# A change to a kernel

A Trainium2 kernel in Tile. Each change is traced through the code before it is run; then its result is given, and at the end why.

## The inputs

From the reference program:

~~~python
D_MODEL = 1024
BATCH = 1
SEQ = 1024
DEPTH = 1
DEC_BATCH = 8
DEC_SEQ = 8
PAST_LEN = 2048
PAGE_SIZE = 128
N_HEADS = 8
QK_NOPE = 64
QK_ROPE = 32
V_DIM = 64
Q_LORA = 256
KV_LORA = 256
MLA_WIDTH = N_HEADS * V_DIM
ATTN_SCALE = 1.0 / math.sqrt(QK_NOPE + QK_ROPE)
ROPE_BASE = 10000.0
Q_BLOCK = 128
LRU_WIDTH = 512
LRU_BLOCKS = 8
LRU_BLOCK = LRU_WIDTH // LRU_BLOCKS
CONV_W = 4
LRU_C = 8.0
EPS = 1e-6
IN_WIDTHS = (Q_LORA, KV_LORA, QK_ROPE, MLA_WIDTH, LRU_WIDTH, LRU_WIDTH, D_MODEL, D_MODEL)
IN_COLS = sum(IN_WIDTHS)
kernel_name = 'hybrid_mla_rglru_decode_step'
~~~

The reference program's inputs, by name, type and shape:

~~~text
x_prompt: float32 [1, 1024, 1024]
x_sample: float32 [8, 8, 1024]
c_prompt: float32 [1, 1024]
c_sample: float32 [8, 1024]
cache_ckv: float32 [1, 160, 128, 256]
cache_kpe: float32 [1, 160, 128, 32]
state_conv: float32 [1, 8, 3, 512]
state_lru: float32 [1, 8, 512]
page_table: int32 [8, 16]
ada_w: float32 [1, 1024, 3072]
ada_b: float32 [1, 3072]
norm_w: float32 [1, 1024]
w_in: float32 [1, 1024, 4128]
q_norm_w: float32 [1, 256]
kv_norm_w: float32 [1, 256]
w_uq: float32 [1, 256, 8, 96]
w_uk: float32 [1, 256, 8, 64]
w_uv: float32 [1, 256, 8, 64]
conv_w: float32 [1, 4, 512]
conv_b: float32 [1, 512]
lru_wa: float32 [1, 8, 64, 64]
lru_ba: float32 [1, 512]
lru_wx: float32 [1, 8, 64, 64]
lru_bx: float32 [1, 512]
lru_lambda: float32 [1, 512]
w_oa: float32 [1, 512, 1024]
w_ob: float32 [1, 512, 1024]
w_out: float32 [1, 1024, 1024]
final_norm_w: float32 [1024]
~~~

## The kernel

This version passes the check below. Parts that the changes do not touch are left out, as marked.

~~~python
import math
from contextlib import ExitStack
import concourse.bass as bass
import concourse.tile as tile
from concourse import bass_utils, mybir
from concourse._compat import with_exitstack
from concourse.masks import make_identity
F32 = mybir.dt.float32
F32R = mybir.dt.float32r
BF16 = mybir.dt.bfloat16
I32 = mybir.dt.int32
AF = mybir.ActivationFunctionType
OP = mybir.AluOpType
AX = mybir.AxisListType
PSUM = bass.MemoryType.PSUM
P = 128
D = 1024
NP = 1024
NB, NT = 8, 8
NS = NB * NT
N = NP + NS
KC = D // P
H = 8
PAGES = 16
EPS = 1e-6
SCALE = 1.0 / math.sqrt(96.0)
NEG = -1e30
GRP = [(0, 364), (364, 362), (726, 362)]
NU = 3 + NP + NB * 11
NC = NU - 3
CGRP = [(0, 372), (372, 370), (742, 370)]
V_BSH, V_BSC, V_NW, V_QW, V_CW, V_CB, V_BA, V_BX, V_LAM, V_H0, V_ST = 0, 8, 16, 24, 26, 42, 46, 50, 54, 58, 90
V_ALL = V_ST + 4 * 24
C_SEL, C_SELP, C_SELS, C_SUB, C_ALL = 0, 16, 144, 208, 209
@with_exitstack
def trunk_step(ctx: ExitStack, tc: tile.TileContext, a, o):
    nc = tc.nc
    V, S, G, T = nc.vector, nc.scalar, nc.gpsimd, nc.tensor
    PACE = 7.1
    def f(ap):
        return ap.bitcast(F32)
    def split(hi, lo, src):
        S.copy(hi, src)
        V.tensor_tensor(lo, src, f(hi), OP.subtract)
    clk = [0.0]
    def cost(out):
        return max(0.03, 4.18e-4 * math.prod(out.shape[1:]))
    def mm(out, lhs, rhs, start, stop):
        clk[0] += cost(out)
        T.matmul(out, lhs, rhs, start=start, stop=stop)
    def tp(out, x, eye):
        clk[0] += cost(out)
        T.transpose(out, x, eye)
    def mm4(out, lhs, rhs, start, stop, beside=1):
        clk[0] += 4 * cost(out) / beside
        T.matmul(out, lhs, rhs, start=start, stop=stop)
    def mm3(out, lhs, rhs, start, stop):
        clk[0] += 3 * cost(out)
        T.matmul(out, lhs[0], rhs[0], start=start, stop=False)
        T.matmul(out, lhs[0], rhs[1], start=False, stop=False)
        T.matmul(out, lhs[1], rhs[0], start=False, stop=stop)
    def pool(stack, name, bufs=1, **kw):
        return stack.enter_context(tc.tile_pool(name=name, bufs=bufs, reuse_waits="tile", **kw))
    const = pool(ctx, "const")
    state = pool(ctx, "state", 4)
    dram = ctx.enter_context(tc.tile_pool(name="dram", bufs=1, space=bass.MemoryType.DRAM))
    g_dram = dram.tile([20, P, N], F32, name="g_dram")
    vec = const.tile([P, V_ALL], F32, name="vec")
    cst = const.tile([P, C_ALL], F32, name="cst")
    sgs = const.tile([P, D], F32, name="sgs")
# ... lines 71 to 74 left out
    ident = const.tile([P, P], F32, name="ident")
    make_identity(nc, ident)
    ident_b = const.tile([P, P], BF16, name="ident_b")
    V.tensor_copy(ident_b, ident)
    ident_r = const.tile([P, P], F32R, name="ident_r")
    V.tensor_copy(ident_r, ident)
    mneg = const.tile([P, P], BF16, name="mneg")
    V.memset(mneg, 0.0)
    G.affine_select(mneg, mneg, pattern=[[-1, P]], compare_op=OP.is_ge, fill=NEG, base=0, channel_multiplier=1)
    nhalf = const.tile([P, 1], F32, name="nhalf")
    V.memset(nhalf, -0.5)
    epst = const.tile([P, 1], F32, name="epst")
    V.memset(epst, EPS)
    ats = const.tile([P, 4, NS], F32, name="ats")
    def rms_pow(out, ss, width, tmp):
        n = out.shape[0]
        G.tensor_scalar(tmp, ss, 1.0 / width, EPS, OP.mult, OP.add)
        G.tensor_tensor(out, tmp, nhalf[:n], OP.pow)
    w_u0 = [state.tile([P, KC, P], F32R, name=f"wu{x}", tag="L") for x in "hl"]
    L = {c: state.tile([P, NU], F32, name=f"L{c}", tag="L") for c in (2, 3)}
    with ExitStack() as px_:
        hp = pool(px_, "hp", side="right")
        rk = hp.tile([P, 9, 64], F32, name="rk")
        kvw = hp.tile([P, 256], F32, name="kvw")
        sc = hp.tile([P, KC, 32], F32, name="sc")
        hs = hp.tile([P, KC, NS], F32, name="hs")
        wp_ctx = ExitStack()
        wp = pool(wp_ctx, "wp", 2, side="right")
        hh = [hp.tile([P, N], F32R, name=f"hh{k}") for k in range(KC)]
        hl = [hp.tile([P, N], F32R, name=f"hl{k}") for k in range(KC)]
        def weights(src, halves=(0, 1), w=None):
            w = w or [wp.tile([P, KC, P], F32R, name=f"w{x}") for x in ("hi", "lo")]
            for j in halves:
                raw = wp.tile([P, 512], F32, name="wraw", bufs=3)
                raw = raw.rearrange("p (k j) -> p k j", k=KC // 2)
                nc.sync.dma_start(raw, src[:, 4 * j:4 * j + 4])
                split(w[0][:, 4 * j:4 * j + 4], w[1][:, 4 * j:4 * j + 4], raw)
            return w
        def u_evac(c, ps, g):
            s, n = GRP[g]
            m = min(n, NP - s)
            S.copy(L[c][:, 3 + s:3 + s + m], ps[:, :m])
            if m < n:
                S.copy(L[c][:, 3 + NP:].rearrange("p (b t) -> p b t", b=NB)[:, :, 3:],
                       ps[:, m:n].rearrange("p (b t) -> p b t", b=NB))
        with ExitStack() as pb, tc.manual_schedule(engines={mybir.EngineType.PE}):
            p1 = pool(pb, "p1", 2)
            pj = pool(pb, "pj1", 4, space=PSUM)
            pt = pool(pb, "pt1", 2, space=PSUM)
            px = pool(pb, "px1", 2, space=PSUM)
            S.activation(sc, cT, AF.Sigmoid)
            V.tensor_tensor(sc, sc, cT, OP.mult)
            lam = vec[:, V_LAM:V_LAM + 4]
            sp = const.tile([P, 8], F32, name="sp")
            sw = const.tile([P, 6, 4], F32, name="sw")
            V.tensor_scalar(sw[:, 0], lam, -1.0, None, OP.mult)
            V.tensor_tensor(sw[:, 1], sw[:, 0], lam, OP.min)
            S.activation(sw[:, 2], sw[:, 1], AF.Exp)
            V.tensor_scalar(sw[:, 3], sw[:, 2], 2.0, None, OP.add)
            V.reciprocal(sw[:, 3], sw[:, 3])
            V.tensor_tensor(sw[:, 3], sw[:, 3], sw[:, 2], OP.mult)
            V.tensor_tensor(sw[:, 4], sw[:, 3], sw[:, 3], OP.mult)
            V.tensor_scalar(sw[:, 5], sw[:, 4], 1.0 / 19, None, OP.mult)
            for n in range(8, 0, -1):
                V.scalar_tensor_tensor(sw[:, 5], sw[:, 5], 1.0 / (2 * n + 1), sw[:, 4], OP.add, OP.mult)
            V.scalar_tensor_tensor(sw[:, 5], sw[:, 5], 1.0, sw[:, 3], OP.add, OP.mult)
# ... lines 141 to 144 left out
            bsc1 = p1.tile([P, 8], F32, name="bsc1", bufs=1)
            V.tensor_scalar(bsc1, vec[:, V_BSC:V_BSC + 8], 1.0, None, OP.add)
            aff = p1.tile([P, KC, 2, 16], F32, name="aff", bufs=1)
            xT = p1.tile([P, KC, N], F32, name="xT", bufs=1)
            def ada_load(k):
                aw = p1.tile([P, KC, 256], F32, name="aw", bufs=3)
                nc.sync.dma_start(aw, a["ada_ss"][k])
                return aw
            def ada_sum(aw):
                ps = px.tile([P, 256], F32, name="pada", tag="px")
                for j in range(KC):
                    t = j % 4
                    T.matmul(ps[32 * t:32 * t + 32, :], sc[:, j, :], aw[:, j, :], start=j < 4, stop=j >= 4)
                sa = p1.tile([P, 256], F32, name="sa")
                S.copy(sa, ps)
                return sa
            def ada_turn(k, sa):
                ps = px.tile([P, 2, 4, 32], F32, name="padt", tag="px")
                for j in range(2):
                    T.transpose(ps[:, j].rearrange("p t c -> p (t c)"), sa[:, j * P:(j + 1) * P], ident)
                s = p1.tile([P, 2, 9], F32, name="ads")
                V.tensor_reduce(s, ps.rearrange("p j t c -> p j c t")[:, :, 0:9, :], AX.X, OP.add)
                V.tensor_scalar(aff[:, k, 0, 0:9], s[:, 0, :], vec[:, V_BSH + k:V_BSH + k + 1], None, OP.add)
                V.tensor_scalar(aff[:, k, 1, 0:9], s[:, 1, :], bsc1[:, k:k + 1], vec[:, V_NW + k:V_NW + k + 1],
                                OP.add, OP.mult)
            xs = {}
            def x_load(i):
                n = P if i < 8 else NS
                if i == 6:
                    xs[6] = p1.tile([P, KC, 256], F32, name="aw", bufs=3).rearrange("p a b -> p (a b)")
                    xs[6], xs[7] = xs[6][:, :D], xs[6][:, D:]
                elif i != 7:
                    xs[i] = p1.tile([P, D], F32, name="x", bufs=6)
                nc.sync.dma_start(xs[i][:n], a["xp"][i * P:(i + 1) * P] if i < 8 else a["xs"])
            def x_norm(i):
                n, x = P if i < 8 else NS, xs[i]
                st = p1.tile([P, 4], F32, name="st", bufs=4)
                S.activation(L[3][:n, :D], x[:n], AF.Square, accum_out=st[:n, 0:1])
                rms_pow(st[:n, 2:3], st[:n, 0:1], D, st[:n, 1:2])
                G.tensor_scalar(L[2][:n, i % 2 * P:i % 2 * P + P], ident[:n], 0.0, st[:n, 2:3], OP.mult, OP.add)
            xps = {}
            def x_turn(i):
                n, x = P if i < 8 else NS, xs[i]
                for j in range(2):
                    ps, tag = ((pt, "pt"), (pj, "pj"), (pj, "pj"))[(2 * i + j) % 3]
                    ps = xps[i, j] = ps.tile([P, 4, P], F32, name="pxt", tag=tag)
                    for k in range(4):
                        T.transpose(ps[:, k, :n], x[:n, (4 * j + k) * P:(4 * j + k + 1) * P], ident[:n, :n])
            def x_scale(i):
                n = P if i < 8 else NS
                ps = px.tile([P, P], F32, name="prr", tag="px")
                T.transpose(ps[:, :n], L[2][:n, i % 2 * P:i % 2 * P + P], ident[:n, :n])
                rr = L[2][:, 2 * P + i % 2 * P:2 * P + i % 2 * P + n]
                S.copy(rr, ps[:, :n])
                for j in range(2):
                    V.tensor_tensor(xT[:, 4 * j:4 * j + 4, i * P:i * P + n], xps[i, j][:, :, :n],
                                    rr.rearrange("p t -> p () t").to_broadcast((P, 4, n)), OP.mult)
            def h_part(k, s, n):
                h = L[2 + k % 2][:, :N]
                m = min(s + n, NP)
                G.tensor_scalar(h[:, s:m], xT[:, k, s:m], aff[:, k, 1, 0:1], aff[:, k, 0, 0:1], OP.mult, OP.add)
                if s + n > NP:
                    h3 = hs[:, k].rearrange("p (b t) -> p b t", b=NB)
                    V.tensor_tensor(h3, xT[:, k, NP:].rearrange("p (b t) -> p b t", b=NB),
                                    aff[:, k, 1, 1:9].rearrange("p b -> p b ()").to_broadcast((P, NB, NT)), OP.mult)
                    V.tensor_tensor(h3, h3, aff[:, k, 0, 1:9].rearrange("p b -> p b ()").to_broadcast((P, NB, NT)),
                                    OP.add)
                    split(hh[k][:, NP:], hl[k][:, NP:], hs[:, k])
                split(hh[k][:, s:m], hl[k][:, s:m], h[:, s:m])
            pu = {}
            def u_part(k, c, g):
                s, n = GRP[g]
                if k == 0:
                    pu[c, g] = (pj if g < 2 else pt).tile([P, 512], F32, name=f"pu{c}{g}", tag="pj" if g < 2 else "pt")
                mm3(pu[c, g][:, :n], [w[:, k, :] for w in u01[c]], [hh[k][:, s:s + n], hl[k][:, s:s + n]],
                    k == 0, k == KC - 1)
            for i in range(8):
                x_load(i)
            for i in range(10):
                if i < 9:
                    x_norm(i)
                    x_turn(i)
                if i > 0:
                    x_scale(i - 1)
                if i == 0:
                    x_load(8)
                if i == 2:
                    aw = ada_load(0)
                if i == 3:
                    u01 = [weights(a["w_in"][c], (0,), (w_u0, None)[c]) for c in range(2)]
                    aw1 = ada_load(1)
                if i == 5:
                    sa = ada_sum(aw)
                if i == 6:
                    ada_turn(0, sa)
            aw = ada_load(2)
            h_part(0, *GRP[0])
            h_part(0, *GRP[1])
            h_part(0, *GRP[2])
            sa = ada_sum(aw1)
            for k in range(KC):
                if 0 < k and k + 2 < KC:
                    aw = ada_load(k + 2)
                if k == 0:
                    for c in range(2):
                        weights(a["w_in"][c], (1,), u01[c])
                if k == 3:
                    w_u2 = weights(a["w_in"][2])
                for g in range(3):
                    for c in range(2):
                        u_part(k, c, g)
                    if k + 1 < KC and g == 0:
                        ada_turn(k + 1, sa)
                        for j in range(3):
                            h_part(k + 1, *GRP[j])
                    if k + 2 < KC and g == 1:
                        sa = ada_sum(aw)
            for c in range(2):
                L[c] = state.tile([P, NU], F32, name=f"L{c}", tag="L")
                for g in range(3):
                    u_evac(c, pu[c, g], g)
        pj = pool(px_, "pj", 3, space=PSUM)
        pc = pool(px_, "pc", 5, space=PSUM)
        def bank(name, dtype=F32, shape=(P, 512)):
            return pc.tile(list(shape), dtype, name=name, tag="pc")
        def project(w, done, groups=GRP, beside=()):
            for g, (s, n) in enumerate(groups):
                ps = pj.tile([P, 512], F32, name="pj", tag="pj")
                for k in range(KC):
                    mm3(ps[:, :n], [x[:, k, :] for x in w], [hh[k][:, s:s + n], hl[k][:, s:s + n]],
                        k == 0, k == KC - 1)
                    if k == KC - 1:
                        done(g, s, n, ps)
                    yield
                next(beside, None)
        def gate_sums(k, q):
            aw = wp.tile([P, 512], F32, name="wraw", bufs=3)
            nc.sync.dma_start(aw.rearrange("p (k j) -> p k j", k=4), a["ada_g"][k, :, 4 * q:4 * q + 4])
            yield
            ps = pj.tile([P, P], F32, name="pada", tag="pj")
            for t in range(4):
                mm(ps[32 * t:32 * t + 32, :], sc[:, 4 * q + t, :], aw[:, P * t:P * t + P], start=True, stop=True)
            to = sgs[:, P * k:P * k + P]
            if q == 0:
                V.tensor_copy(to, ps)
            else:
                V.tensor_tensor(to, to, ps, OP.add)
            if k == 7 and q == 1:
                nc.sync.dma_start(sgs[9:10], a["gate_b"])
        def spill(c):
            def done(g, s, n, ps):
                ev = cc.tile([P, 364], F32, name="ev", bufs=2)
                (S.copy if g == 1 else V.tensor_copy)(ev[:, :n], ps[:, :n])
                nc.sync.dma_start(g_dram[c, :, s:s + n], ev[:, :n])
            return done
        def gate_lru(c):
            def done(g, s, n, ps):
                U = L[c]
                sg = cc.tile([P, 364], F32, name="ev", bufs=2)
                S.activation(sg[:, :n], ps[:, :n], AF.Tanh, scale=0.5)
                V.scalar_tensor_tensor(sg[:, :n], sg[:, :n], 1.0, ps[:, :n], OP.add, OP.mult)
                m = min(n, NP - s)
                V.scalar_tensor_tensor(U[:, s:s + m], sg[:, :m], 0.5, U[:, s:s + m], OP.mult, OP.mult)
                if m < n:
                    V.scalar_tensor_tensor(U[:, NP:N].rearrange("p (b t) -> p b t", b=NB),
                                           sg[:, m:n].rearrange("p (b t) -> p b t", b=NB), 0.5,
                                           U[:, NP + 3:NU].rearrange("p (b t) -> p b t", b=NB)[:, :, :8],
                                           OP.mult, OP.mult)
            return done
        tiles = [(c, lambda g, s, n, ps, c=c: u_evac(c, ps, g)) for c in (2, 3)]
# ... lines 315 to 317 left out
        def dense():
            w[0] = w_u2
            def beside(n):
                w[n + 1] = weights(a["w_in"][tiles[n + 1][0] if n + 1 < len(tiles) else 8])
                m = n - 2
                sums = gate_sums(m // 2, m % 2) if 0 <= m < 16 else iter(())
                next(sums, None)
                yield
                next(sums, None)
                yield
            for n, (_, done) in enumerate(tiles):
                yield from project(w[n], done, GRP, beside(n))
        dense_ = dense()
        STEP = 0.46
        def fill(us):
            n = math.ceil(us / STEP)
            for _ in range(n):
                next(dense_, None)
        with ExitStack() as pd:
            cc = pool(pd, "cc", side="right")
            smask = cc.tile([P, NB, 64], BF16, name="smask")
            nc.gpsimd.dma_start(smask, a["smask"])
            isel = cc.tile([P, P], BF16, name="isel")
            V.memset(isel, 0.0)
            V.tensor_copy(isel[0:64, 0:64], ident[0:64, 0:64])
            nc.sync.dma_start(rk, a["ropek"])
            nc.sync.dma_start(kvw, a["kvw"].to_broadcast((P, 256)))
            pt = cc.tile([P, NB], I32, name="pt")
            nc.sync.dma_start(pt, a["pt"])
            idx = cc.tile([P, 5, NB], I32, name="idx")
            V.tensor_scalar(idx[:, 4, :], pt, 8.0, cst[:, C_SUB:C_SUB + 1], OP.mult, OP.add)
            for j in range(4):
                V.tensor_scalar(idx[:, j, :], idx[:, 4, :], 4.0, float(j), OP.mult, OP.add)
            cnew = cc.tile([NS, 512], F32R, name="cnew")
            knew = cc.tile([NS, 64], F32R, name="knew")
            ctn = cc.tile([P, 2, 2, NS], F32R, name="ctn")
            ktn = cc.tile([P, NS], F32R, name="ktn")
            V.memset(f(ktn[64:128]), 0.0)
            qa = cc.tile([P, 2, H, NS], F32, name="qa")
            qr = cc.tile([P, H, NS], F32, name="qr")
            ol = cc.tile([P, 2, H, NS], F32, name="ol")
            kpn = []
            def kv_finish(i, m, ps, tmp_pool, ck_pool):
                tk = slice(i * P, i * P + m)
                sq = tmp_pool.tile([P, 256], F32, name="kvsq")
                st = tmp_pool.tile([P, 4], F32, name="kst", bufs=2)
                S.activation(sq[:m], ps[:m, :256], AF.Square, accum_out=st[:m, 0:1])
                rms_pow(st[:m, 2:3], st[:m, 0:1], 256, st[:m, 1:2])
                ck = ck_pool.tile([P, 256], F32, name="ck", bufs=1 if i == 7 else 2)
                kn = kpn[i // 4][:, i % 4, :] if i < 8 else tmp_pool.tile([P, 64], F32, name="kn")
                V.scalar_tensor_tensor(ck[:m], ps[:m, :256], st[:m, 2:3], kvw[:m], OP.mult, OP.mult)
                kp = tmp_pool.tile([P, 64], F32, name="kp", bufs=2)
# ... lines 370 to 378 left out
            def sample_queries(kq):
                ps = bank("pkvq")
                raws = {}
                for j in range(3):
                    raws[j] = kq.tile([P, 544], F32, name="kqr", bufs=3)
                    nc.sync.dma_start(raws[j], a["w_kvq"][j])
                yield 5.0
                for k in range(KC):
                    for j in range(k + 2, k + 3 if 0 < k < KC - 2 else 0):
                        raws[j] = kq.tile([P, 544], F32, name="kqr", bufs=3)
# ... lines 389 to 393 left out
                for q in range(2):
                    wq.append(kq.tile([P, 4, 2, P], F32, name=f"wq{q}"))
                    nc.sync.dma_start(wq[q], a["w_uq"][4 * q:4 * q + 4].rearrange("h p j c -> p h j c"))
                for j in range(2):
                    wk.append(kq.tile([64, H, P], F32, name=f"wk{j}"))
# ... lines 399 to 402 left out
                ql_ = kq.tile([NS, 256], F32, name="ql_")
                sq = kq.tile([P, 256], F32, name="kvsq")
                st = kq.tile([P, 4], F32, name="kst", bufs=2)
                S.copy(ql_, ps[NS:, :256])
                S.activation(sq[:NS], ql_, AF.Square, accum_out=st[:NS, 0:1])
                rms_pow(st[:NS, 2:3], st[:NS, 0:1], 256, st[:NS, 1:2])
                V.tensor_scalar(sq[:NS], ql_, st[:NS, 2:3], None, OP.mult)
                yield 7.0
                pt_ = bank("pkt", F32, (P, 2, P))
                for j in range(2):
                    tp(pt_[:, j, :NS], ck[:NS, j * P:(j + 1) * P], ident[:NS, :NS])
                split(ctn[:, 0], ctn[:, 1], pt_[:, 0:2, :NS])
                pk = bank("pkn", F32R, (P, P))
# ... lines 416 to 418 left out
                qln = kq.tile([P, 2, NS], F32, name="qln")
                for j in range(2):
                    tp(pt_[:, j, :NS], sq[:NS, j * P:(j + 1) * P], ident[:NS, :NS])
                    V.tensor_scalar(qln[:, j], pt_[:, j, :NS], vec[:, V_QW + j:V_QW + j + 1], None, OP.mult)
                yield 3.0
# ... lines 424 to 429 left out
                t1 = kq.tile([P, 2, 4, 32], F32, name="qt1")
                qt = kq.tile([P, 4, P], F32, name="qt")
# ... lines 432 to 437 left out
                qn = kq.tile([64, 2, 4, NS], F32, name="qn")
                ps = bank("pqa", F32, (P, 4, 2, NS))
                for h in range(4):
                    tp(ps[:, h].rearrange("p q t -> p (q t)"), qt[:, h, :], ident)
                ps = ps.rearrange("p h q t -> p q h t")
                S.copy(qn, ps[0:64])
# ... lines 444 to 452 left out
            def recurrence(p2):
                for c in range(4):
                    U = L[c]
# ... lines 456 to 459 left out
                    cv = p2.tile([P, 9, 3], F32, name="cv", bufs=2)
# ... lines 461 to 464 left out
                    uc = p2.tile([P, NU], F32, name="uc", bufs=2)
# ... lines 466 to 469 left out
                    for q in range(2):
                        raw = p2.tile([P, P], F32, name="gwr", bufs=2)
                        nc.sync.dma_start(raw, a["gate_w"][q, c])
                        w = [p2.tile([P, P], F32R, name=f"gw{x}", bufs=4) for x in "hl"]
# ... lines 474 to 476 left out
                    r = p2.tile([P, NU], F32, name="r")
                    gi = p2.tile([P, NU], F32, name="gi")
                    for s, n in CGRP:
                        uh = p2.tile([P, 372], F32R, name="uh", bufs=2)
                        ul = p2.tile([P, 372], F32R, name="ul", bufs=2)
# ... lines 482 to 490 left out
                    G.tensor_tensor(b, b, uc[:, :NC], OP.mult)
                    S.activation(uc[:, :NC], aa, AF.Square)
                    V.scalar_tensor_tensor(th, uc[:, :NC], 1.0, th, OP.add, OP.mult)
                    S.activation(th, th, AF.Sqrt)
# ... lines 495 to 498 left out
                    lo_ = p2.tile([P, 9], F32, name="lo", bufs=2)
# ... lines 500 to 503 left out
            def interleave(*streams):
                at, live = [0.0] * len(streams), list(streams)
                while any(live):
                    for i, x in enumerate(live):
                        if x and at[i] <= clk[0]:
                            wait = next(x, None)
                            if wait is None:
# ... lines 511 to 517 left out
            with ExitStack() as pq:
                kq = pool(pq, "kq")
                p2 = pool(pq, "p2")
                interleave(recurrence(p2), sample_queries(kq))
            with ExitStack() as pq:
                p4 = pool(pq, "p4")
                qp = [p4.tile([P, 2, 2, H, NT], F32R, name=f"qp{i}") for i in range(2)]
                for x in qp:
# ... lines 526 to 529 left out
                KEY = (0, 2, 1, 3)
# ... lines 531 to 533 left out
                def fetch(b, j):
                    if j == 0:
                        qab = p4.tile([P, 2, 2, H, NT], F32R, name="qab", bufs=2)
# ... lines 537 to 542 left out
                        kr = p4.tile([P, 16, 32], F32, name="kr", bufs=2)
                        nc.gpsimd.indirect_dma_start(kr.rearrange("p k r -> p (k r)"), None, kpe_rows,
                                                     bass.IndirectOffsetOnAxis(ap=idx[:, 4, b:b + 1], axis=0))
                        batch[b] = (qab, qpb, kr, p4.tile([64, 32], F32, name="sst", bufs=2), [])
# ... lines 547 to 549 left out
                    raw = p4.tile([P, 4, 256], F32, name="raw", bufs=2)
                    nc.gpsimd.indirect_dma_start(raw.rearrange("p k r -> p (k r)"), None, ckv_rows,
                                                 bass.IndirectOffsetOnAxis(ap=idx[:, j, b:b + 1], axis=0))
                    nat = p4.tile([P, 2, 4, 256], F32R, name="nat", bufs=2)
                    G.tensor_scalar(nat[:, 0], raw, 1.0, 0.0, OP.mult, OP.add)
                    V.tensor_tensor(nat[:, 1], raw, f(nat[:, 0]), OP.subtract)
                    kn = p4.tile([P, 4, 2, 32], F32R, name="skn", bufs=2)
                    split(kn[:, :, 0, :], kn[:, :, 1, :], kr[:, 4 * j:4 * j + 4])
                    return nat, kn
                def turn_keys(j, got):
# ... lines 560 to 563 left out
                    for i in range(2):
                        for r in range(2):
# ... lines 566 to 568 left out
                            t_ = p4.tile([P, 512], F32R, name="tt", bufs=6)
# ... lines 570 to 574 left out
                    kt_ = p4.tile([P, 256], F32R, name="skt", bufs=2)
                    S.copy(kt_, f(pt_).rearrange("p a b -> p (a b)"))
                    return tt, kt_
                def attend(b, j, got, turned):
# ... lines 579 to 590 left out
                    tmp = p4.tile([64, 512], F32, name="stmp")
                    S.copy(tmp[:, :n], ps[64:128, :n])
                    pr = p4.tile([64, 512], F32, name="spr", bufs=2)
                    V.tensor_tensor_reduce(pr[:, :n], ps[0:64, :n], tmp[:, :n], 1.0, NEG, OP.add, OP.max,
                                           accum_out=st[:, j:j + 1])
                    V.tensor_scalar(st[:, 16 + j:17 + j], st[:, j:j + 1], -SCALE, None, OP.mult)
                    S.activation(pr[:, :n], pr[:, :n], AF.Exp, bias=st[:, 16 + j:17 + j], scale=SCALE,
                                 accum_out=st[:, 8 + j:9 + j])
                    yield 3.0
                    m = P if j < 4 else NS
                    pt_ = bank("ptp", F32, (P, 4, 64))
                    for k in range(nt):
                        tp(pt_[:m, k, :], pr[:, k * P:k * P + m], ident[:64, :64])
                    pT = p4.tile([P, 4, P], F32R, name="spt", bufs=2)
                    split(pT[:m, :nt, :64], pT[:m, :nt, 64:], pt_[:m, :nt])
# ... lines 606 to 611 left out
                    t1 = p4.tile([64, 256], F32, name="so1")
                    S.copy(t1, po[64:128, :256])
                    oj = p4.tile([64, 256], F32, name="soj", bufs=6)
# ... lines 615 to 625 left out
                    acc = p4.tile([64, 256], F32, name="sacc")
# ... lines 627 to 631 left out
                    for i in range(2):
                        tp(pt_[:, i, :], acc[:, i * P:i * P + P], ident[:64, :64])
                    for i in range(2):
                        V.tensor_copy(bt(ol[:, i], b), pt_[:, i, :].rearrange("p (h t) -> p h t", h=H))
                def sample_attention():
# ... lines 637 to 640 left out
                    def advance():
                        for x in live:
                            if x[0] <= clk[0]:
                                wait = next(x[1], None)
                                if wait is None:
                                    live.remove(x)
                                else:
                                    x[0] = clk[0] + wait
                                return True
                        return False
                    for n, (b, j) in enumerate(todo):
# ... lines 652 to 660 left out
                        advance()
                        while clk[0] < begun + (PACE if j < 4 else PACE / 2) or len(live) > 2:
                            if not advance():
                                yield
# ... lines 665 to 671 left out
            with ExitStack() as pq:
                p5 = pool(pq, "p5")
                ols = [p5.tile([P, 2, H, NS], F32R, name=f"ols{x}") for x in "hl"]
                split(ols[0], ols[1], ol)
                wvs = []
                for q in range(2):
                    raw = p5.tile([P, 2, 256], F32, name="swvr", bufs=2)
                    nc.sync.dma_start(raw, a["w_uv"][q])
                    wvs.append([p5.tile([P, 2, 256], F32R, name=f"swv{x}{q}") for x in "hl"])
# ... lines 681 to 694 left out
        slab_ctx = ExitStack()
        slab = pool(slab_ctx, "slab")
        ct = [[slab.tile([P, N], F32R, name=f"ct{x}{j}", tag="lat", bufs=8) for x in "hl"] for j in range(2)]
        ql = [[slab.tile([P, N], F32R, name=f"ql{x}{j}", tag="lat", bufs=8) for x in "hl"] for j in range(2)]
        csr = slab.tile([P, NP], F32, name="csr")
        sq1 = slab.tile([P, NP], F32, name="sq1", tag="keys", bufs=2)
        keys = [slab.tile([P, 2, N], F32R, name=f"keys{i}", tag="keys", bufs=2)[:, :, :NP] for i in range(2)]
        qbuf, qs, wq, wv, cks, k0 = [], {}, {}, {}, {}, []
        HALF = [(0, 512), (512, 512)]
        def load_split(src, shape, name):
            n = math.prod(shape)
            raw = slab.tile([P, 512], F32, name=name + "r", tag="wr")
            nc.sync.dma_start(raw[:, :n], src)
            hi = slab.tile([P] + shape, F32R, name=name + "h")
            lo = slab.tile([P] + shape, F32R, name=name + "l")
            split(hi.rearrange("p a b -> p (a b)"), lo.rearrange("p a b -> p (a b)"), raw[:, :n])
            return hi, lo
        def make_keys(pr, acc):
            w = load_split(a["w_uk"][pr], [2, P], "wk")
            for g in range(2):
                tk = slice(g * 512, g * 512 + 512)
                ps = acc("pk")
                for j in range(2):
                    mm3(ps, [x[:, j, :] for x in w], (ct[j][0][:, tk], ct[j][1][:, tk]), j == 0, j == 1)
                for e in range(2):
                    kt = keys[(2 * pr + e) % 3]
                    split(kt[0:64, 0, tk], kt[0:64, 1, tk], ps[64 * e:64 * e + 64, :])
                yield
        def make_query(h, tmp, acc):
            w = wq.pop(h) if h in wq else load_split(a["w_uq"][h], [2, P], "wq")
            for g, (s, n) in enumerate(HALF):
# ... lines 726 to 729 left out
                t = tmp.tile([P, 512], F32, name="qt", bufs=2)
                V.tensor_tensor(t, ps, csr[:, s:s + n], OP.mult)
                if h == 0 and g < 1:
                    split(q[:, 0], q[:, 1], t)
                else:
# ... lines 735 to 737 left out
        def latent_turn(i, acc):
            tk = slice(i * P, i * P + P)
            pt_ = acc("pkt")
            for j in range(2):
                T.transpose(pt_[:, j * P:j * P + P], cks[i][:, j * P:(j + 1) * P], ident)
            for j in range(2):
                split(ct[j][0][:, tk], ct[j][1][:, tk], pt_[:, j * P:j * P + P])
        def rotary_keys(g, acc):
            tk = slice(g * 512, g * 512 + 512)
            ps = acc("kT")
            for q in range(4):
                T.transpose(ps[:64, q * P:(q + 1) * P], kpn[g][:, q, :], ident)
            split(keys[0][64:128, 0, tk], keys[0][64:128, 1, tk], ps[:64])
        with ExitStack() as pq:
            sqs = {(j, g): (csr if j == 0 else sq1)[:, s:s + n] for g, (s, n) in enumerate(HALF) for j in range(2)}
            def q_latent(j):
                def done(g, s, n, ps):
                    qw = vec[:, V_QW + j:V_QW + j + 1]
                    S.activation(ql[j][0][:, s:s + n], ps[:, :n], AF.Copy, scale=qw)
                    V.scalar_tensor_tensor(ql[j][1][:, s:s + n], ps[:, :n], qw, f(ql[j][0][:, s:s + n]),
                                           OP.mult, OP.subtract)
                    S.activation(sqs[j, g], ps, AF.Square)
                return done
            ws = [w[len(tiles)], weights(a["w_in"][9])]
            pkv = pool(pq, "pkv")
            wkv = []
            def kv_weights(k, tmp, raw):
                nc.sync.dma_start(raw, a["w_kvq"][k, :, 256:])
                w = [tmp.tile([P, 288], F32R, name=f"kv{x}{k}") for x in "hl"]
                split(w[0], w[1], raw)
                wkv.append(w)
            for k in range(KC - 1):
                kv_weights(k, pkv, wp.tile([P, 512], F32, name="wraw", bufs=3)[:, :288])
# ... lines 771 to 773 left out
            wp_ctx.close()
            p6 = pool(pq, "p6")
            kpn += [x.tile([P, 4, 64], F32, name=f"kpn{i}") for i, x in enumerate((p6, slab))]
            ones = p6.tile([P, P], F32, name="ones")
            V.memset(ones, 1.0)
            kv_weights(KC - 1, p6, p6.tile([P, 288], F32, name="kvr"))
            def query_tables(g):
                s, n = HALF[g]
                ps = bank("qss")
                G.tensor_tensor(sqs[0, g], sqs[0, g], sqs[1, g], OP.add)
                T.matmul(ps, ones, sqs[0, g], start=True, stop=True)
                rq = p6.tile([P, 512], F32, name="rq")
                S.activation(rq, ps, AF.Sqrt, bias=epst, scale=1.0 / 256)
                V.reciprocal(rq, rq)
                rt = p6.tile([P, 512], F32, name="rt")
                nc.sync.dma_start(rt, a["ropeq"][:, s:s + n])
                V.scalar_tensor_tensor(csr[:, s:s + n], rt, SCALE, rq, OP.mult, OP.mult)
            k0[:] = [make_keys(0, lambda name: k0[1](name)), bank]
            for i in range(8):
# ... lines 793 to 807 left out
                if i == 6:
                    next(k0[0])
    attn_pool = pool(ctx, "attn", 4, side="right")
    at = [attn_pool.tile([P, N], F32, name=f"at{j}", tag="at") for j in range(4)]
    for j in range(4):
        G.tensor_copy(at[j][:, NP:], ats[:, j])
    with ExitStack() as pc:
        p3 = pool(pc, "p3")
        ps_j = pc.enter_context(tc.tile_pool(name="ps_j", bufs=2, space=PSUM))
        ps_t = pc.enter_context(tc.tile_pool(name="ps_t", bufs=2, space=PSUM))
        ps_s = pc.enter_context(tc.tile_pool(name="ps_s", bufs=2, space=PSUM))
        keys.append(p3.tile([P, 2, NP], F32R, name="keys2"))
        qbuf += [p3.tile([P, 2, 512], F32R, name=f"q{i}") for i in range(3)]
        diag = [p3.tile([P, 2, 256], F32R, name=f"diag{i}") for i in range(2)]
        start = [0]
        def acc(name):
            start[0] += 1
            if start[0] < 10 and start[0] % 2 == 0:
                return ps_t.tile([P, 512], F32, name=name, tag="tr")
            return ps_j.tile([P, 512], F32, name=name, tag="pj")
        vals = {}
        def make_value(q, i):
# ... lines 830 to 836 left out
            v = p3.tile([P, 2, 2, P], F32R, name="v", bufs=10)
# ... lines 838 to 842 left out
        def scores(h, qb):
# ... lines 844 to 849 left out
            ps = ps_s.tile([P, 2, 512], F32, name="sc", tag="sc")
# ... lines 851 to 856 left out
            mx = p3.tile([P, 4], F32, name="mx", bufs=6)
            V.tensor_reduce(mx[:, 1:2], ps[:, :nch, :used], AX.XY, OP.max, negate=True)
            pr = p3.tile([P, 512 * nch], F32, name=f"pr{nch}", bufs=4)
            S.activation(pr[:, :w].rearrange("p (a b) -> p a b", a=nch), ps[:, :nch, :used], AF.Exp,
                         bias=mx[:, 1:2], accum_out=mx[:, 2:3])
            V.reciprocal(mx[:, 3:4], mx[:, 2:3])
            G.tensor_scalar(pr[:, :w], pr[:, :w], mx[:, 3:4], 0.0, OP.mult, OP.add)
            probs[h, qb] = pr
        turned = {}
        def turn(h, g, j):
            pT = [p3.tile([P, 2, 256], F32R, name=f"pt{x}", bufs=6) for x in "hl"]
            pr = [probs[h, 2 * g + i] for i in range(2)]
            ps = ps_t.tile([P, 2, 2, P], F32, name="ptr", tag="tr")
            for k in range(2):
                for i in range(2):
                    if not (j == g and k == 1 and i == 0):
                        kc = 2 * j + k
                        T.transpose(ps[:, k, i, :], pr[i][:, kc * P:(kc + 1) * P], ident)
            if j < g:
                split(pT[0], pT[1], ps.rearrange("p k i q -> p k (i q)"))
# ... lines 877 to 881 left out
        def weigh(h, g):
            e = h % 2
            po = ps_j.tile([P, 512], F32, name="po", tag="pj")
            dg = diag[units.index((h, g)) % 2]
            for k in range(2 * g + 2):
# ... lines 887 to 889 left out
                T.matmul(po[:, :256], st, mv[1], start=False, stop=k == 2 * g + 1)
                if k % 2 and k < 2 * g + 1:
                    yield
            hr, lr = (slice(0, 64), slice(64, 128)) if e == 0 else (slice(64, 128), slice(0, 64))
            tmp = p3.tile([P, 256], F32, name="at_", bufs=1)
# ... lines 895 to 897 left out
        def values(q, ks):
            for k in ks:
                make_value(q, k)
                yield
        def side(h, g):
            r = []
            if h + 1 < H and g == 0:
                side.q = make_query(h + 1, p3, acc)
                side.k = make_keys((h + 1) // 2, acc)
            if h + 1 < H:
                if g == 0 or g == (2 if h + 2 < H else 1):
                    r.append(side.q)
                if h % 2 and g < 2:
                    r.append(side.k)
            if (h == 0 or h == 4) and g < 3:
                r += [values(h // 4, [2 * g + 2]), values(h // 4, [2 * g + 3])]
            if h == 3 and g == 3:
                r += [values(1, [0]), values(1, [1])]
            return r
        units = [(h, g if h + 1 < H else 3 - g) for h in range(H) for g in range(4)]
        def score(n, i):
            if n < len(units):
                h, g = units[n]
                scores(h, 2 * g + i)
            yield
        if True:
# ... lines 924 to 950 left out
            for _ in prev:
                pass
    pm = pool(ctx, "pm", side="right")
    part = [pm.tile([P, NP + 2 * NS], F32, name=f"part{c}", tag=f"mg{c}") for c in range(KC)]
    merged, msample = {}, {}
    lru = [[slab.tile([P, N], F32R, name=f"lru{x}{j}", tag="lat", bufs=8) for x in "hl"] for j in range(4)]
    for j in range(4):
        for s, n in GRP:
            split(*[x[:, s:s + n] for x in (*lru[j], L[j])])
    wo = {}
    def out_weights(k, hi, lo):
        wo[k] = (hi, lo)
        for j in range(2):
            js = slice(512 * j, 512 * j + 512)
            raw = slab.tile([P, 512], F32, name="oraw", tag=("wvh", "wr", "wvl")[(2 * k + j) % 3 if k > 3 else 0])
            nc.sync.dma_start(raw, a["w_out"][k * P:(k + 1) * P, js])
            split(hi[:, js], lo[:, js], raw)
            yield
    with ExitStack() as pe, tc.manual_schedule(engines={mybir.EngineType.PE}):
        py = pool(pe, "py", 2)
        ps_y = pool(pe, "ps_y", 8, space=PSUM)
        att = [slab.tile([P, 2, N], F32R, name=f"att{j}", tag="keys", bufs=2) for j in range(2)]
        att += [py.tile([P, 2, N], F32R, name=f"att{j}", bufs=1) for j in (2, 3)]
        att = [(x[:, 0], x[:, 1]) for x in att]
        def branch(src, c, xs, g_at):
            raw = slab.tile([P, 512], F32, name="yraw", tag=("wr", "wvl")[c % 2]).rearrange("p (k j) -> p k j", k=4)
            nc.sync.dma_start(raw, src[c])
            w = state.tile([P, 2, 4, P], F32R, name="yw", tag="L")
            split(w[:, 0], w[:, 1], raw)
            sg = state.tile([P, N], F32, name="sg", tag="L")
            nc.sync.dma_start(sg, g_dram[g_at + c])
            S.activation(sg, sg, AF.Tanh, scale=0.5)
            for g, (s, n) in enumerate(GRP):
                ps = ps_y.tile([P, 512], F32, name="py", tag="py")
                for k in range(4):
                    mm3(ps[:, :n], (w[:, 0, k, :], w[:, 1, k, :]), [x[:, s:s + n] for x in xs[k]], k == 0, k == 3)
                yield slice(s, s + n), n, ps, sg
        def gate_a(j):
            for s, n in GRP:
                ga = py.tile([P, 364], F32, name="ga")
                nc.sync.dma_start(ga[:, :n], g_dram[j, :, s:s + n])
                gs = py.tile([P, 364], F32, name="gs")
                S.activation(gs[:, :n], ga[:, :n], AF.Tanh, scale=0.5)
                V.scalar_tensor_tensor(ga[:, :n], gs[:, :n], 1.0, ga[:, :n], OP.add, OP.mult)
                V.scalar_tensor_tensor(at[j][:, s:s + n], ga[:, :n], 0.5, at[j][:, s:s + n], OP.mult, OP.mult)
            split(att[j][0], att[j][1], at[j])
# ... lines 997 to 1001 left out
        HALF_ = [slice(0, 512), slice(512, 1024)]
        gate = [slab.tile([P, D], F32, name="gate", tag="csr"), attn_pool.tile([P, N], F32, name="gate_s", tag="at")]
        sg_ = []
        def gate_split():
            sg_[:] = [attn_pool.tile([P, N], F32R, name=f"sg{x}", tag="at") for x in "hl"]
            sel = attn_pool.tile([P, N], F32R, name="sel", tag="at")[:, :C_SUB]
            V.tensor_copy(sel, cst[:, :C_SUB])
            split(sg_[0][:, :D], sg_[1][:, :D], sgs)
            sg_.append(sel)
        def gates():
            for j, c0 in enumerate((C_SELP, C_SELS)):
                for js in HALF_:
                    ps = ps_y.tile([P, 512], F32, name="pgb", tag="py")
                    m = P if j == 0 else NS
                    for i in range(2):
                        mm(ps[:m], sg_[2][:, c0:c0 + m], sg_[i][:, js], i == 0, i == 1)
                    S.copy(gate[j][:m, js], ps[:m])
        for c in range(KC):
# ... lines 1020 to 1023 left out
            if c % 2 == 0:
                ow = out_weights(c // 2, *[slab.tile([P, N], F32R, name=f"wo{x}{c // 2}", tag="lat", bufs=8)[:, :D]
# ... lines 1026 to 1028 left out
            for tk, n, ps, sg in branch(a["w_oa"], c, att, 4):
                t = py.tile([P, 364], F32, name="yt", bufs=3)
# ... lines 1031 to 1033 left out
            mg = pm.tile([P, NP + 2 * NS], F32R, name=f"mgh{c}", tag=f"mg{c}")
            merged[c] = [mg[:, :NP], pm.tile([P, NP], F32R, name=f"mgl{c}")]
# ... lines 1036 to 1044 left out
    with ExitStack() as pe, tc.manual_schedule(engines={mybir.EngineType.PE}):
        po_ = pool(pe, "po")
        ps_o = pool(pe, "ps_out", 8, space=PSUM)
        for k in range(4, 6):
            w = slab.tile([P, 2, N], F32R, name=f"wo{k}", tag="keys", bufs=2)
            for _ in out_weights(k, w[:, 0, :D], w[:, 1, :D]):
                pass
        for k in range(6, 8):
            for _ in out_weights(k, *[po_.tile([P, D], F32R, name=f"wo{x}{k}") for x in "hl"]):
                pass
        gain = po_.tile([P, D], F32, name="gain")
        nc.sync.dma_start(gain, a["gain"].to_broadcast((P, D)))
        def out_tiles(tiles, cuts, last=False):
            size = {i: P if i < 8 else NS for i in tiles}
            xs = {}
            for i in tiles:
                xs[i] = attn_pool.tile([P, N], F32, name="xo", tag="at")
                nc.sync.dma_start(xs[i][:size[i], :D], a["xp"][i * P:(i + 1) * P] if i < 8 else a["xs"])
            ps = {(i, js.start): ps_o.tile([P, 512], F32, name="pout", tag="po") for i in tiles for js in cuts}
            order = [(k, i, js) for k in range(KC) for i in tiles for js in cuts]
# ... lines 1065 to 1075 left out
            for i in tiles:
                m, x = size[i], xs[i]
                st = const.tile([P, 8], F32, name="ost", bufs=2)
                for c, js in enumerate(cuts):
                    n = js.stop - js.start
                    t = state.tile([P, 512], F32, name="ot", tag="L")
# ... lines 1082 to 1086 left out
                    V.tensor_tensor(x[:m, js], x[:m, js], t[:m, :n], OP.add)
                    S.activation(t[:m, :n], x[:m, js], AF.Square, accum_out=st[:m, 4 + c:5 + c])
                    if last:
                        G.tensor_tensor(x[:m, js], x[:m, js], gain[:m, js], OP.mult)
# ... lines 1091 to 1105 left out
_OUTS = {"y": (N, D), "ckv": (N, 256), "kpe": (N, 32), "conv": (P, 4, 9, 3), "lru": (P, 4, 9)}
def _layout(i):
    import numpy as np
    c = np.ascontiguousarray
    i = {k: np.asarray(v) for k, v in i.items()}
    r = {"xp": c(i["x_prompt"][0]), "xs": c(i["x_sample"].reshape(NS, D)),
         "cache_ckv": c(i["cache_ckv"][0]), "cache_kpe": c(i["cache_kpe"][0])}
    cT = np.zeros((P, KC, 32), np.float32)
    cT[:, :, 0:1] = i["c_prompt"].reshape(1, KC, P).transpose(2, 1, 0)
    cT[:, :, 1:9] = i["c_sample"].reshape(NB, KC, P).transpose(2, 1, 0)
    r["cT"] = cT
    r["pt"] = c(np.repeat(i["page_table"].T, 8, axis=0))
    per = lambda v: v.reshape(-1, P).T
    vec = np.zeros((P, V_ALL), np.float32)
# ... lines 1120 to 1123 left out
    for at, name in ((V_CB, "conv_b"), (V_BA, "lru_ba"), (V_BX, "lru_bx"), (V_LAM, "lru_lambda")):
# ... lines 1125 to 1133 left out
    r["kvw"] = c(i["kv_norm_w"])
    w_in = i["w_in"][0]
    order = np.r_[1056:1568, 1568:2080, 0:256, 544:1056, 2080:3104, 3104:4128]
    r["w_in"] = c(w_in[:, order].reshape(KC, P, 30, P).transpose(2, 1, 0, 3))
    swap = np.r_[16:32, 0:16]
    r["w_kvq"] = c(w_in[:, :544].reshape(KC, P, 544))
    uq = i["w_uq"][0]
    uq = np.concatenate([uq, uq[:, :, 64 + swap]], 2).reshape(2, P, H, P)
# ... lines 1142 to 1156 left out
    pos = np.r_[np.arange(NP), 2048 + np.tile(np.arange(NT), NB)].astype(np.float32)
# ... lines 1158 to 1182 left out
def kernel(**inputs):
# ... lines 1184 to 1187 left out
    a = {k: nc.dram_tensor(k, v.shape, mybir.dt.from_np(v.dtype), kind="ExternalInput").ap() for k, v in arrays.items()}
    o = {k: nc.dram_tensor("out_" + k, v, F32, kind="ExternalOutput").ap() for k, v in _OUTS.items()}
# ... lines 1190 to 1202 left out
~~~

## The check

Each version is built for the chip and then run in the instruction-level simulator with its race detector on. The run must end, and the outputs must be finite and agree with the reference within bounds. A version can fail by a data race, a semaphore race, a deadlock, NaN or inf, wrong values, a read of memory that it has not written, or a refusal by the build. The simulator fills memory that was never written with NaN and refuses most reads of bytes that still belong to an earlier tile. Tile gives a tile its slot at its first write; tiles of one tag take their slots in the order in which the code first writes them, while other ready work may be reordered; a deadlock over slots is found when the kernel is built.

## Change 1, to the kernel above

~~~diff
--- before.py
+++ after.py
@@ -174,27 +174,33 @@
                     xs[6] = p1.tile([P, KC, 256], F32, name="aw", bufs=3).rearrange("p a b -> p (a b)")
                     xs[6], xs[7] = xs[6][:, :D], xs[6][:, D:]
                 elif i != 7:
-                    xs[i] = p1.tile([P, D], F32, name="x", bufs=6)
+                    xs[i] = p1.tile([P, D], F32, name="x", bufs=5)
                 nc.sync.dma_start(xs[i][:n], a["xp"][i * P:(i + 1) * P] if i < 8 else a["xs"])
             def x_norm(i):
                 n, x = P if i < 8 else NS, xs[i]
                 st = p1.tile([P, 4], F32, name="st", bufs=4)
-                S.activation(L[3][:n, :D], x[:n], AF.Square, accum_out=st[:n, 0:1])
+                if i < 8:
+                    sq = xT[:, :, i * P:i * P + P]
+                    S.activation(sq, x.rearrange("p (k t) -> p k t", k=KC), AF.Square, accum_out=st[:, 0:1])
+                else:
+                    sq = p1.tile([P, D], F32, name="x", bufs=5)
+                    S.activation(sq[:n], x[:n], AF.Square, accum_out=st[:n, 0:1])
                 rms_pow(st[:n, 2:3], st[:n, 0:1], D, st[:n, 1:2])
-                G.tensor_scalar(L[2][:n, i % 2 * P:i % 2 * P + P], ident[:n], 0.0, st[:n, 2:3], OP.mult, OP.add)
-            xps = {}
+                rb[i] = p1.tile([P, P], F32, name="rb")
+                G.tensor_scalar(rb[i][:n], ident[:n], 0.0, st[:n, 2:3], OP.mult, OP.add)
+            xps, rb = {}, {}
             def x_turn(i):
                 n, x = P if i < 8 else NS, xs[i]
                 for j in range(2):
-                    ps, tag = ((pt, "pt"), (pj, "pj"), (pj, "pj"))[(2 * i + j) % 3]
+                    ps, tag = (pt, "pt") if i > 5 or (2 * i + j) % 3 == 0 else (pj, "pj")
                     ps = xps[i, j] = ps.tile([P, 4, P], F32, name="pxt", tag=tag)
                     for k in range(4):
                         T.transpose(ps[:, k, :n], x[:n, (4 * j + k) * P:(4 * j + k + 1) * P], ident[:n, :n])
             def x_scale(i):
                 n = P if i < 8 else NS
                 ps = px.tile([P, P], F32, name="prr", tag="px")
-                T.transpose(ps[:, :n], L[2][:n, i % 2 * P:i % 2 * P + P], ident[:n, :n])
-                rr = L[2][:, 2 * P + i % 2 * P:2 * P + i % 2 * P + n]
+                T.transpose(ps[:, :n], rb[i][:n], ident[:n, :n])
+                rr = p1.tile([P, P], F32, name="rr")[:, :n]
                 S.copy(rr, ps[:, :n])
                 for j in range(2):
                     V.tensor_tensor(xT[:, 4 * j:4 * j + 4, i * P:i * P + n], xps[i, j][:, :, :n],
@@ -218,41 +224,65 @@
                     pu[c, g] = (pj if g < 2 else pt).tile([P, 512], F32, name=f"pu{c}{g}", tag="pj" if g < 2 else "pt")
                 mm3(pu[c, g][:, :n], [w[:, k, :] for w in u01[c]], [hh[k][:, s:s + n], hl[k][:, s:s + n]],
                     k == 0, k == KC - 1)
-            for i in range(8):
+            for i in range(3):
                 x_load(i)
-            for i in range(10):
+            aw = ada_load(0)
+            u01 = [weights(a["w_in"][c], (0,), (w_u0, None)[c]) for c in range(2)]
+            for i in range(3, 6):
+                x_load(i)
+            aw1 = ada_load(1)
+            for i in range(6, 9):
+                x_load(i)
+            aw2 = ada_load(2)
+            def x_step(i):
                 if i < 9:
                     x_norm(i)
                     x_turn(i)
                 if i > 0:
                     x_scale(i - 1)
-                if i == 0:
-                    x_load(8)
-                if i == 2:
-                    aw = ada_load(0)
-                if i == 3:
-                    u01 = [weights(a["w_in"][c], (0,), (w_u0, None)[c]) for c in range(2)]
-                    aw1 = ada_load(1)
-                if i == 5:
-                    sa = ada_sum(aw)
-                if i == 6:
-                    ada_turn(0, sa)
-            aw = ada_load(2)
+            def u_parts(k, g):
+                for c in range(2):
+                    u_part(k, c, g)
+            for i in range(3):
+                x_step(i)
+            sa = ada_sum(aw)
+            x_step(3)
+            ada_turn(0, sa)
             h_part(0, *GRP[0])
+            x_step(4)
+            u_parts(0, 0)
+            x_step(5)
+            x_step(6)
             h_part(0, *GRP[1])
+            sa = ada_sum(aw1)
+            u_parts(0, 1)
+            x_step(7)
+            ada_turn(1, sa)
+            h_part(1, *GRP[0])
+            h_part(1, *GRP[1])
+            x_step(8)
+            u_parts(1, 0)
+            x_step(9)
             h_part(0, *GRP[2])
-            sa = ada_sum(aw1)
-            for k in range(KC):
-                if 0 < k and k + 2 < KC:
+            u_parts(1, 1)
+            h_part(1, *GRP[2])
+            for c in range(2):
+                weights(a["w_in"][c], (1,), u01[c])
+            sa = ada_sum(aw2)
+            u_parts(0, 2)
+            ada_turn(2, sa)
+            for j in range(3):
+                h_part(2, *GRP[j])
+            aw = ada_load(3)
+            u_parts(1, 2)
+            sa = ada_sum(aw)
+            for k in range(2, KC):
+                if k + 2 < KC:
                     aw = ada_load(k + 2)
-                if k == 0:
-                    for c in range(2):
-                        weights(a["w_in"][c], (1,), u01[c])
                 if k == 3:
                     w_u2 = weights(a["w_in"][2])
                 for g in range(3):
-                    for c in range(2):
-                        u_part(k, c, g)
+                    u_parts(k, g)
                     if k + 1 < KC and g == 0:
                         ada_turn(k + 1, sa)
                         for j in range(3):
~~~

### Trace

1. The hunks, in order.
   - `x_load`: tag `x` goes from 6 to 5 slots.
   - `x_norm`: the Square output leaves `L[3]` for `xT[:, :, i*P:i*P+P]` (i < 8) or a fresh `x` tile `sq` (i = 8). The broadcast matrix leaves `L[2]` for the new tag `rb` [P,128], 2 slots.
   - `x_turn`: the tag rule becomes `(pt, "pt") if i > 5 or (2 * i + j) % 3 == 0 else (pj, "pj")`. `pj` has 4 banks and `pt` has 2.
   - `x_scale`: reads `rb[i]`; `rr` is a new tag with 2 slots.
   - Driver: loads are reordered (three `ada_load`, the first weight halves). `x_step`, `h_part`, `ada_sum`, `ada_turn` and `u_parts` are interleaved, so the `pu` accumulators for g < 2 (in `pj`) open while `x_turn` still runs. The k loop begins at 2.

2. SBUF space. Tag `x` loses one slot of 1024 * 4 = 4096 bytes. `rb` adds 2 * 512 = 1024 and `rr` adds 1024. The net is 2048 bytes less, so there is no space question.

3. Does the Square into `xT` clash with the later result? `sq = xT[:, :, i * P:i * P + P]` is [P,8,128], and `x.rearrange("p (k t) -> p k t", k=KC)` is [P,8,128]. ScalarE writes it, then `x_scale(i)` overwrites the same columns on VectorE. That is a write after write on one tracked tile, and the second write depends on `st` through `rb[i]` anyway. `h_part` reads only after `x_scale`. For i = 6 and 7 `xs` is a 1024-column slice of an `aw` tile, so the rearrange holds. Closed.

4. `rb` and `rr` are written before being read. `G.tensor_scalar(rb[i][:n], ident[:n], 0.0, st...)` fills all 128 columns of n rows; the transpose reads `rb[i][:n]`. `rr` is cut to `[:, :n]` and filled by `S.copy(rr, ps[:, :n])` on 128 partitions. GpSimd touches only SBUF here. `rb[i+1]` exists before `rb[i]` is consumed, which needs two slots, and there are two. Closed.

5. SBUF slots of `x` and `aw`. The `x` tiles are x0..x5, x8, then `sq` of i = 8. x5 takes the slot of x0, x8 that of x1, and `sq` that of x2, each read last by an early `x_norm`/`x_turn`. The `aw` tiles are ada 0, ada 1, x6/x7, ada 2. Ada 2 needs the slot of ada 0, free after `sa = ada_sum(aw)`, which stands before `x_step(3)` and needs no later load. Ada 3 takes the slot of ada 1, summed before `u_parts(0, 1)`. Closed.

6. Are the tokens ready for each `h_part`? `h_part(0, *GRP[0])` reads tokens 0..363, which are tiles 0 to 2; `x_step(3)` has run `x_scale(2)`. `h_part(0, *GRP[1])` reads 364..725, up to tile 5, scaled in `x_step(6)`. `h_part(0, *GRP[2])` reads to 1087 and follows `x_step(9)`, which scales tile 8. For k = 1 the first two groups stand after `x_step(7)` and the last after `x_step(9)`. Closed.

7. PSUM slots. The block runs under `tc.manual_schedule(engines={mybir.EngineType.PE})`, so TensorE instructions keep the code's order. A bank of an `xps` tile is released by the `V.tensor_tensor(xT..., xps[i, j]..., rr...)` of `x_scale(i)`. That needs `rr`, which needs the TensorE transpose of `rb[i]` in `x_scale(i)`. `x_step(i)` runs `x_turn(i)` first and `x_scale(i - 1)` after it.
   Tags by (2i + j) % 3:
   - i = 0: pt, pj
   - i = 1: pj, pt
   - i = 2: pj, pj
   - i = 3: pt, pj
   - i = 4: pj, pt
   - i = 5: pj (10 % 3 = 1), pj (11 % 3 = 2)
   - i = 6, 7, 8: pt, pt

8. Walk of `pj` (4 banks). After `x_turn(2)`: x0j1, x1j0, x2j0, x2j1, all four held or already released by scale 0 and scale 1. `x_turn(3)` takes x0j1's bank, free since `x_scale(0)`. `x_scale(2)` follows in `x_step(3)`. `x_turn(4)` takes x1j0's bank. `u_parts(0, 0)` opens `pu[0,0]` and `pu[1,0]` in the banks of x2j0 and x2j1. They stay held until `u_evac` after the whole k loop. At that point `pj` holds x3j1 (released by `x_scale(3)` in `x_step(4)`), x4j0, pu00 and pu10.

9. `x_step(5)`: does `x_turn(5)` find two free `pj` banks? Live are pu00, pu10 and x4j0, so one bank is free (x3j1's). x5j0 takes it. x5j1 is the fifth live tile in four banks and must wait for x4j0. Its reader is in `x_scale(4)`, whose `T.transpose(ps[:, :n], rb[i][:n], ...)` stands after `x_turn(5)` on TensorE. `rr` for i = 4 cannot exist before that transpose, so the VectorE multiply cannot release x4j0. The transposes of x5j1 wait for a release that a later TensorE instruction must feed: a cycle.

10. Is there an escape through an earlier scale? `x_step(4)` calls `x_scale(i - 1)` with i = 4, which is `x_scale(3)`. No other call of `x_scale(4)` precedes `x_turn(5)`. `pu` tiles cannot be written later, as `u_parts(0, 0)` precedes `x_step(5)` in the same TensorE order. No escape.

11. The same question for `pt` (2 banks) at `x_step(7)`. x6 takes both banks in `x_turn(6)` (x3j0 and x4j1 released by then). `x_turn(7)` wants both again, yet `x_scale(6)` comes after `x_turn(7)` in `x_step(7)`. That is a second cycle of the same kind, and `x_turn(8)` against `x_scale(7)` is a third. The old rule spread two consecutive i over six banks with no accumulator open, so four live tiles always fitted.

12. Remaining places. Accumulators: `start` is k == 0 for each `pu`, each in its own bank, and `u_parts(1, g)` always follows `u_parts(0, g)`, so no `first_mm` clears another group's bits (the Trainium skill's page "PSUM — Partial Sum Buffer" ties that clearing to one bank and the quadrants written). Weight half 0 covers k 0..3, and half 1 is requested before k = 4. `sa` is rebound only after its `ada_turn`. In the loop `ada_turn(k + 1, sa)` at k = 2 uses ada 3, summed after `u_parts(1, 2)`. These close.

13. Weighing. Space, initialisation and values hold on the printed lines. The slot cycles of steps 9 and 11 do not depend on timing, since TensorE order is fixed in this block. First met is x5j1 waiting for the `pj` bank of x4j0; behind it stand the `pt` cycles at i = 7 and 8. The forecast is a deadlock over PSUM slots, found as the kernel is built.

Verdict before the run: it deadlocks (chance of passing: 5 in 100).

### Result

The version deadlocked.

~~~text
DeadlockException: Deadlock detected!
Tile pxt_339 (needed by I-340, InstMatmult from kernel.py::198) is waiting for a slot of tag 'pj' of pool 'pj1' (bufs=4); all of that tag's slots are held by pu00_320, pu10_324, pxt_304, pxt_334.
Tile rb_354 (needed by I-355, InstTensorScalarPtr from kernel.py::190) is waiting for a slot of tag 'rb' (without tag= or offset=, a tile's tag is its name) of pool 'p1' (bufs=2); all of that tag's slots are held by rb_302, rb_332.
Tile aw_531 (needed by I-532, InstDMACopy from kernel.py::151) is waiting for a slot of tag 'aw' (without tag= or offset=, a tile's tag is its name) of pool 'p1' (bufs=3); all of that tag's slots are held by aw_186, aw_188, aw_193.
Tile whi_929 (needed by I-933, InstTensorCopy from kernel.py::43) is waiting for a slot of tag 'whi' (without tag= or offset=, a tile's tag is its name) of pool 'wp' (bufs=2); all of that tag's slots are held by whi_174, whi_603.
Tile wraw_1170 (needed by I-1171, InstDMACopy from kernel.py::110) is waiting for a slot of tag 'wraw' (without tag= or offset=, a tile's tag is its name) of pool 'wp' (bufs=3); all of that tag's slots are held by wraw_1166, wraw_931, wraw_935.
If the tiles on a line above must be live at the same time, raise bufs= for their tag or give some of them another tag.
  line 1220, in kernel: with tile.TileContext(nc) as tc:
~~~

## Trying a fix

Step 9 found this fault: pxt_339 is x5j1, pxt_334 x5j0, pxt_304 x4j0, beside pu00_320 and pu10_324. Step 11's two `pt` cycles stand behind it. A repair must put `x_scale(i - 1)` ahead of `x_turn(i)` once accumulators are open.

~~~diff
--- before.py
+++ after.py
@@ -238,6 +238,9 @@
                 if i < 9:
                     x_norm(i)
+                if i > 4:
+                    x_scale(i - 1)
+                if i < 9:
                     x_turn(i)
-                if i > 0:
+                if 0 < i < 5:
                     x_scale(i - 1)
             def u_parts(k, g):
~~~

At step 5 `x_scale(4)` now frees the bank of x4j0, so x5 and two accumulators fill `pj` exactly. `x_scale(5)` frees two banks before `u_parts(0, 1)`; tiles 6, 7 and 8 use both `pt` banks in turn, and the last scale precedes `u_parts(0, 2)`. `rb` still holds at most two live tiles and no slot is added. The remaining risk is a fault in the interleaved loads or values that the build had hidden; a pass is likely. Chance of passing: 88 in 100.

The patched version passed the check.

The passing run shows that the patch cures the fault for the check; it was not run on a chip. "A repair must put" is too strong: moving `u_parts(0, 0)` behind `x_step(6)` would also break the `pj` cycle, though not the two `pt` cycles. From step 5 on, the turn loses its lead over the previous scale. At i = 6 that order is not needed, since `x_scale(3)` has freed the `pt` bank of x3j0 and `x_scale(4)` that of x4j1. No run tested the `pt` cycles at 7 and 8 apart from the `pj` cycle at 5.

## Why change 1 failed

The rule is in the code: under `manual_schedule` TensorE keeps the code's order, so a bank that a turn needs must be released through TensorE instructions that stand earlier. `bufs` sets how many tiles of one tag may be live. Before the change no `pu` accumulator was open during the turns, and the tag rule left room for both tiles of two consecutive i, so a turn could stand ahead of the previous scale.

On a chip. The build stops while the instructions are being ordered, so no program exists and nothing reaches a chip.

The trace in hindsight. Steps 7 to 10 decided it, and they hold: the holders in the message match the claimants that they name. Step 11's further cycles, `pt` at i = 7 and again at i = 8, are not in the message, because the build stopped at i = 5. They follow from the fixed order and the new tag rule, which gives both tiles of each i above 5 to the two `pt` banks, and the patched version scales first at those steps too. The lines that steps 3 to 6 close are unchanged in the patched version, apart from the order inside `x_step`, and its passing run agrees with them.

To carry over. When a change opens long-lived PSUM accumulators between pipelined steps whose TensorE order is fixed, or moves the steps' own tiles to fewer banks, count the live tiles per tag at each first write, and check that every release it needs is fed by TensorE instructions that stand earlier.
